# A change to a kernel

A Trainium2 kernel in Tile. Each change is traced through the code before it is run; then its result is given, and at the end why.

## The inputs

From the reference program:

~~~python
D_MODEL = 1024
BATCH = 1
SEQ = 128
DEPTH = 1
DEC_BATCH = 1
DEC_SEQ = 512
PAST_LEN = 128
GRID_W = 64
EPS = 1e-6
CONV_W = 3
N_BRANCH = 4
D_A = 256
H_B = 4
DK_B = 64
DV_B = 64
DQK_B = H_B * DK_B
D_B = H_B * DV_B
HGRN_CHUNK = 32
H_C = 4
HD_C = 64
D_C = H_C * HD_C
NA_ROWS = 8
NA_COLS = 16
NA_QCB = NA_COLS
NA_KCB = 2 * NA_COLS
G_D = 4
D_D = 256
CHUNK_D = 128
D_FF = 2816
IN_SIZES = (D_A, D_A, D_A, DQK_B, DQK_B, DQK_B, D_B, D_B, D_C, D_C, D_C, D_D, D_D)
W_IN = sum(IN_SIZES)
IN_SPLITS = tuple(int(s) for s in np.cumsum(IN_SIZES)[:-1])
kernel_name = 'hybrid_gated_mixers_diffusion_step'
_drawn_inputs = setup_inputs
def setup_inputs(seed: int = 0) -> dict:
    key = jax.random.key(seed)
    ks = jax.random.split(key, 32)
    f32 = jnp.float32
    D = D_MODEL
    def nrm(i, shape, scale):
        return jax.random.normal(ks[i], shape, f32) * scale
    return {
        'x_prompt': nrm(0, (BATCH, SEQ, D), 1.0),
        'x_sample': nrm(1, (DEC_BATCH, DEC_SEQ, D), 1.0),
        'cache_k': nrm(2, (DEC_BATCH, DEPTH, H_C, PAST_LEN, HD_C), 1.0),
        'cache_v': nrm(3, (DEC_BATCH, DEPTH, H_C, PAST_LEN, HD_C), 1.0),
        'state_hgrn': nrm(4, (DEC_BATCH, DEPTH, 2, H_B, DK_B, DV_B), 0.5),
        'c': nrm(5, (DEC_BATCH, D), 1.0),
        'c_ctx': nrm(6, (D,), 1.0),
        'norm1_g': 1.0 + nrm(7, (DEPTH, D), 0.05),
        'norm2_g': 1.0 + nrm(8, (DEPTH, D), 0.05),
        'w_ada': nrm(9, (DEPTH, D, 6 * D), 0.5 * D ** -0.5),
        'b_ada': nrm(10, (DEPTH, 6 * D), 0.01),
        'w_in': nrm(11, (DEPTH, D, W_IN), D ** -0.5),
        'conv_a_w': nrm(12, (DEPTH, CONV_W, D_A), CONV_W ** -0.5),
        'conv_a_b': nrm(13, (DEPTH, D_A), 0.01),
        'hgrn_lb': nrm(14, (DEPTH, 2, DQK_B), 0.5),
        'hgrn_norm_g': 1.0 + nrm(15, (DEPTH, D_B), 0.05),
        'na_rpb': nrm(16, (DEPTH, H_C, 2 * NA_ROWS - 1, 2 * NA_COLS - 1), 0.1),
        'gmlp_norm_g': 1.0 + nrm(17, (DEPTH, D_D), 0.05),
        'gmlp_ws': nrm(18, (DEPTH, G_D, CHUNK_D, CHUNK_D), CHUNK_D ** -0.5),
        'gmlp_b': 1.0 + nrm(19, (DEPTH, G_D, CHUNK_D), 0.05),
        'w_br_a': nrm(20, (DEPTH, D_A, D), D_A ** -0.5),
        'w_br_b': nrm(21, (DEPTH, D_B, D), D_B ** -0.5),
        'w_br_c': nrm(22, (DEPTH, D_C, D), D_C ** -0.5),
        'w_br_d': nrm(23, (DEPTH, D_D, D), D_D ** -0.5),
        'w_gate': nrm(24, (DEPTH, D, N_BRANCH * D), D ** -0.5),
        'b_gate': nrm(25, (DEPTH, N_BRANCH * D), 0.01),
        'w_o': nrm(26, (DEPTH, D, D), D ** -0.5),
        'w_up': nrm(27, (DEPTH, D, 2 * D_FF), D ** -0.5),
        'ffn_conv_w': nrm(28, (DEPTH, CONV_W, 2 * D_FF), CONV_W ** -0.5),
        'ffn_conv_b': nrm(29, (DEPTH, 2 * D_FF), 0.01),
        'w_down': nrm(30, (DEPTH, D_FF, D), D_FF ** -0.5),
        'final_norm_g': 1.0 + nrm(31, (D,), 0.05),
    }
def setup_inputs(seed=0):
    import zlib
    import numpy as np
    out = dict(_drawn_inputs(seed))
    spreads = {}
    factors = {'cache_k': 5.01,
     'cache_v': 4.28,
     'state_hgrn': 8.0,
     'norm2_g': 3.999,
     'b_ada': 3.288,
     'conv_a_b': 47.643,
     'hgrn_norm_g': 8.0,
     'na_rpb': 64.0,
     'gmlp_norm_g': 6.602,
     'gmlp_b': 6.509,
     'b_gate': 8.0,
     'ffn_conv_b': 8.0}
    for name, (base, spread) in spreads.items():
        noise = np.random.default_rng([zlib.crc32(name.encode()), seed]).standard_normal(out[name].shape)
        drawn = base * np.exp(spread * noise) if base else spread * noise
        out[name] = __import__('jax').numpy.asarray(drawn.astype(out[name].dtype))
    for name, factor in factors.items():
        out[name] = (out[name] * factor).astype(out[name].dtype)
    return out
~~~

## The kernel

This version passes the check below. Parts that the changes do not touch are left out, as marked.

~~~python
from contextlib import ExitStack
import numpy as np
import concourse.bass as bass
import concourse.tile as tile
from concourse import mybir
from concourse._compat import with_exitstack
F32 = mybir.dt.float32
F32R = mybir.dt.float32r
U8 = mybir.dt.uint8
AF = mybir.ActivationFunctionType
ALU = mybir.AluOpType
AX = mybir.AxisListType
P = 128
HD = [4, 5, 2.1, 7, 2.2, 1.4, 1.5, 5, 2.0, 2, 11]
OUTS = 1
NPAIR = 22
BRIDGE = 4
LORD = "0 8 w00 w10 w20 1 9 2 10 3 11 w01 w11 w21 4 5 12 13"
BOOT = """
sq0 sq1 sc0a sc0b tu0a scv tu0b xo0a. sc1a sq2 bada tu1a warm24 xo0b xo1a sq3 sc1b lbs tu1b sc2a sq4
sc2b tu2a xo1b tu2b ad0 xo2a. sc3a sc3b xo2b. tu3a sc4a ad8 ev0 wh0a sc4b tu4a xo3a tr0 ev8. xo4a. tr8
rd0 tu4b rd8 md0 wh2a tu3b warm8 md8 xo4b hh0 ad1 wl2a xo3b. ev1 m20HH hm0 m00HH wh1a tr1 ad9 rd1 wl0a
m20LH ev9. m10HH wl1a ad2 tr9 ev2. md1 m00LH rd9 m10LH hl0 ad10 md9 tr2 m00HL ev10 hh1 m10HL rd2 tr10
md2 ad3 rd10 md10 m20HL hh2 hm1 m01LH m21LH m21HH hl1 m11LH ev3. m12HH wh0b m12LH hm2 m21HL wh1b m01HL
wl0b m11HL wh2b m02HH m22HH wl1b m22LH m11HH hl2 ad11 tr3 ev11. wl2b m02LH m02HL m22HL rd3 tr11 md3 adj2
rd11 md11 hh3 m12HL evj2 m01HH trj2 adj6 exp hm3 rdj2 hl3 m23HH m03HH m13LH evj6 m13HL m03HL mdj2 trj6
lb m03LH adj3 rdj6 sig mdj6 m23HL evj3 m13HH trj3 m23LH hh4 rdj3 adj7 mdj3 hh5 m24LH evj7 m04LH trj7
m24HH rdj7 hm4. hm5 m25LH m15HH m05LH mdj7 m05HH w3h m14LH hl5 m04HH m25HH hl4 m15LH hh6 m05HL m25HL w3l
m14HL m04HL hh7 m26HH m16HH hm6 m26LH m06HH hm7. m07LH hl6 m07HH m17HH m27HH hl7 m06HL m06LH m16HL m27HL
# ... lines 30 to 36 stand in the diff
TS = 512
HC = 320
D = 1024
EPS = 1e-6
DFF = 2816
NFF = DFF // P
OFF = dict(ax=0, ab=256, ac=512, q=768, ff=1024, fb=1280, i=1536, g=1792,
           cq=2048, ck=2304, cv=2560, du=2816, dv=3072)
SECTIONS = ["ff", "fb", "q", "i", "g", "dv", "du", "ck", "cq", "cv", "ac", "ax", "ab"]
C_C, C_BADA, C_N1, C_N2 = 0, 16, 64, 72
C_CAW, C_CAB, C_LB, C_HN, C_GN, C_BG = 80, 86, 88, 92, 94, 96
PREV = [(0, 320, 1), (320, 511, 321), (512, 639, 513)]
NEXT = [(1, 320, 0), (320, 512, 319), (513, 640, 512)]
@with_exitstack
def tile_step(ctx: ExitStack, tc: tile.TileContext, a: dict, outs: list, dbg=None):
    nc = tc.nc
    y_prompt, y_sample, o_ck, o_cv, o_st = outs
    PSUM = bass.MemoryType.PSUM
    const = ctx.enter_context(tc.tile_pool(name="const", bufs=1))
    big = ctx.enter_context(tc.tile_pool(name="big", bufs=1))
    wp = ctx.enter_context(tc.tile_pool(name="wp", bufs=3))
    rp = ctx.enter_context(tc.tile_pool(name="rp", bufs=3))
    gp = ctx.enter_context(tc.tile_pool(name="gp", bufs=4))
    dram = ctx.enter_context(tc.tile_pool(name="dram", bufs=1, space=bass.MemoryType.DRAM))
    sp = ctx.enter_context(tc.tile_pool(name="sp", bufs=2))
    psg = ctx.enter_context(tc.tile_pool(name="psg", bufs=2, space=PSUM))
    psm = ctx.enter_context(tc.tile_pool(name="psm", bufs=4, space=PSUM))
    now = [0.0]
    jobs = []
    busy = [False]
    def pe(us):
        now[0] += us
    def step(j):
        try:
            j[0] = now[0] + (next(j[1]) or 0.0) * j[2]
        except StopIteration:
            jobs.remove(j)
    def tick(us):
        now[0] += us
        if busy[0]:
            return
        busy[0] = True
        for j in list(jobs):
            if j[0] <= now[0]:
                step(j)
        busy[0] = False
    def start(gen, delay=0.0, slack=1.0):
        jobs.append([now[0] + delay, gen, slack])
    def drain(done):
        busy[0] = True
        while not done():
            assert jobs
            for j in list(jobs):
                step(j)
            now[0] += 1.0
        busy[0] = False
    cnt = [0]
    def nm(s):
        cnt[0] += 1
        return f"{s}_{cnt[0]}"
    def region(tag, shape, dt=F32):
        return big.tile(shape, dt, tag=tag, name=nm(tag))
    def pm():
        return psm.tile([P, 512], F32, tag="m", name=nm("m"))
    def pg():
        return psg.tile([P, 2, 512], F32, tag="g", name=nm("g"))
    fixed, boot = [False], [True]
    class Ordered:
        def __init__(self, eng, flag=fixed):
            self.eng, self.flag = eng, flag
        def __getattr__(self, name):
            f = getattr(self.eng, name)
            def call(*args, **kw):
                r = f(*args, **kw)
                return tc.keep_in_program_order(r) if self.flag[0] else r
            return call if self.flag[0] or self.flag is fixed else f
    ten, vec, pool = [Ordered(e, boot) for e in (nc.tensor, nc.vector, nc.gpsimd)]
    act, mm = Ordered(nc.scalar, boot).activation, ten.matmul
    ovec, opool, oact = Ordered(nc.vector), Ordered(nc.gpsimd), Ordered(nc.scalar).activation
    def dump(name, ap):
        if dbg is not None and name in dbg:
# ... lines 118 to 157 left out
                wraw[i] = rp.tile([P, 8, P], F32, tag="raw", name=nm("raw"))
# ... lines 159 to 179 left out
    def ada_cols(fs, tag, homes, gap, last):
# ... lines 181 to 191 left out
        for f in fs:
# ... lines 193 to 215 left out
            while "hgrn_out" in R and "hgrn_done" not in R:
# ... lines 217 to 244 left out
        raw = rp.tile([P, kt, P], F32, tag="raw", name=nm("raw"))
# ... lines 246 to 263 left out
        raw = rp.tile([P, nk, nc_], F32, tag="raw", name=nm("raw"))
# ... lines 265 to 296 left out
    R = {}
# ... lines 298 to 357 left out
    def hgrn():
# ... lines 359 to 361 left out
        at = region("MG0", [P, 2, 10, P])
# ... lines 363 to 497 left out
        while "g_done" not in R:
# ... lines 499 to 592 left out
    def attn():
        while "yd" not in R:
# ... lines 595 to 778 left out
    def tok_tile(sec, kh, w):
        if kh == 0:
            g0, g1 = pg(), pg()
            R[sec + "_ps"] = [g0[:, 0, :], g0[:, 1, :], g1[:, 0, :], g1[:, 1, :], pm()]
# ... lines 783 to 860 left out
    def g_operands():
        while "cg" not in R:
# ... lines 863 to 868 left out
        while "ya" not in R:
# ... lines 870 to 878 left out
        for i, x, t, key in ((7, a21, "F", "scores"), (5, a22, "X1", "yc"), (6, a11, "X0", "yc")):
            while key not in R:
# ... lines 881 to 899 left out
        r = [rp.tile([P, 10, P], F32, tag="raw", name=nm("raw"))]
        r.append(region("G", [P, 10, P]) if p_ % 2 else rp.tile([P, 10, P], F32, tag="raw", name=nm("raw")))
# ... lines 902 to 987 left out
            gb = gw[p_, "gt", 1] = gp.tile([P, T], F32, tag="gt", name=nm("gb"))
            gprod(b1, p_, 1, True)
            oact(b3 if q >= 0 else ga[:, 0:HC], b1, AF.Copy)
        if q >= 0:
            g_sig(q, 1, gw[q, "gt", 1], gw[q, "gt", 1])
            g_merge(q, 1, g_branch(q, 1))
            if PAIRS[q] in ((0, 3), (1, 3)):
                n_, t, y = ("yb", "E", ybd) if PAIRS[q][0] == 0 else ("yc", "A", ycd)
                R[n_] = region(t, [P, 2, 2, T], F32R)
                pool.dma_start(R[n_], y)
        if not inner:
            return
        if nx:
            g_a(n, r[n])
        gprod(b3, p_, 2, q < 0)
        if q < 0:
            g_split(3, gx["t3"][0])
            ovec.tensor_tensor(ga[:, 0:HC], b3, ga[:, 0:HC], ALU.add)
        g_sig(p_, 0, ga[:, 0:HC], b3 if q >= 0 else ga[:, 0:HC])
        gprod(b1, p_, 6, False)
        oact(gb[:, 0:HC], b1, AF.Copy)
        if nx:
            g_sums(n, r[n])
        b2 = pm()[:, 0:HC]
        gprod(b2, p_, 5, True)
        if nx:
            g_b(n)
        gprod(b1, p_, 7, False)
        oact(gb[:, HC:T], b1, AF.Copy)
        pb = g_branch(p_, 0)
        ovec.tensor_tensor(gb[:, HC:T], b2, gb[:, HC:T], ALU.subtract)
        if nx:
            g_c(n, r[n])
            if n + 1 < GPAIR:
                r[n + 1] = gp_load(n + 1)
        gprod(b1, p_, 4, False)
        g_sig(p_, 0, ga[:, HC:T], b1)
        gprod(b2, p_, 3, False)
        g_merge(p_, 0, pb)
        ovec.tensor_tensor(gb[:, 0:HC], b2, gb[:, 0:HC], ALU.subtract)
    def g_first(r):
        drain(lambda: "ada39" in R)
        g_a(0, r[0])
        g_sums(0, r[0])
        g_b(0)
        g_c(0, r[0])
        return r
    def g_all(r):
        drain(lambda: "gx3" in R)
        r[1] = gp_load(1)
        fixed[0] = True
        for p_ in range(GPAIR + 1):
            if p_ == GPAIR:
                fixed[0] = False
                for j in range(GATES + 1, GATES + 3):
                    ld[j] = units[j][0]()
                    rd[j] = units[j][1](ld[j])
            g_pair(p_, r)
        for n in range(0, 8, 2):
            mh.append(region(MHT[n // 2], [P, 2, 2, T], F32R))
            x = merged[n // 4][:, n % 4:n % 4 + 2, :]
            act(mh[-1][:, 0], x, AF.Copy)
            vec.tensor_tensor(mh[-1][:, 1], x, mh[-1][:, 0].bitcast(F32), ALU.subtract)
    if GPAIR:
        GATES = len(units)
        units.append((lambda: {0: gp_load(0)}, g_first, g_all))
    x2 = []
    hh = []
    st2 = const.tile([P, 16], F32, name="st2")
    wo = {}
    def wo_tile(nh, kk_, w):
        if (nh, kk_) == (0, 0):
            start(up_early(), 1)
            drain(lambda: "ada39" in R)
            grows["g1"] = gain_load(0, "F")
            xr0 = region("X0", [P, 2560])
            xr1 = region("X1", [P, 2560])
            xr2 = region("G", [P, 1280])
            x2.extend([xr0[:, 0:1024], xr0[:, 1024:2048], xr1[:, 0:1024], xr1[:, 1024:2048],
                       xr2[:, 0:1024]])
            for t in range(5):
                pool.dma_start(x2[t], xsrc[t])
            g0, g1, m0 = pg(), pg(), pm()
            wo["acc"] = [m0, g0[:, 0, :], g1[:, 0, :], g0[:, 1, :], g1[:, 1, :]]
        wo[kk_] = w
        if nh == 1 and kk_ < 3:
            return
        for t in range(5):
            m = pm() if nh == 1 else wo["acc"][t]
            for q in (range(4) if nh == 1 else (kk_,)):
                for k in (2 * q, 2 * q + 1):
                    for i, (hx, hw) in enumerate(((0, 0), (0, 1), (1, 0))):
                        mm(m, mh[k // 2][:, hx, k % 2, t * P:(t + 1) * P], wo[q][:, hw, k % 2, :],
                           start=(k == 0 and i == 0), stop=(k == 7 and i == 2))
                    tick(0.65)
            if kk_ < 3:
                continue
            v = 0 if t < 4 else 1
            tmp = gp.tile([P, 512], F32, tag="gt", name=nm("wt"))
            cs = slice(nh * 512, nh * 512 + 512)
            vec.tensor_tensor(tmp, m, grows["g1"][:, v, cs], ALU.mult)
            xs = x2[t][:, cs]
            vec.tensor_tensor(xs, xs, tmp, ALU.add)
            if nh == 1:
                start(norm2(t))
                tick(0)
    x2d = dram.tile([5, P, D], F32, name="x2d")
    def norm2(t):
        if not hh:
            hh.append(region("XH", [P, 4, 4, HC], F32R))
            hh.append(region("XL0", [P, 2, 4, HC], F32R))
            hh.append(region("C", [P, 2, D]))
            hh.append(region("XL1", [P, 2, 4, HC]))
        nc.sync.dma_start(x2d[t], x2[t])
        xn = hh[2][:, t % 2, :]
        act(xn, x2[t], AF.Square, accum_out=st2[:, t:t + 1])
        rstd(st2[:, 8 + t:9 + t], st2[:, t:t + 1], 1, 1.0 / D)
        vec.tensor_scalar(xn, x2[t], st2[:, 8 + t:9 + t], None, ALU.mult)
        if t == 2:
            hh.append(region("X0", [P, 2, 4, HC]))
        yield HD[3]
        v = 0 if t < 4 else 1
        t0, t1 = t * P, (t + 1) * P
        parts = [(c, max(t0, c * HC) - c * HC, min(t1, (c + 1) * HC) - c * HC, max(t0, c * HC) - t0,
                  min(t1, (c + 1) * HC) - t0) for c in range(2) if max(t0, c * HC) < min(t1, (c + 1) * HC)]
        for q in range(2):
            m = pm()
            for k in range(4):
                ten.transpose(m[:, k * P:(k + 1) * P], xn[:, (q * 4 + k) * P:(q * 4 + k + 1) * P],
                                    ident)
            pe(0.43)
            for (c, c0, c1, i0, i1) in parts:
                f = hh[3 + c][:, q]
                for k in range(4):
                    kk_ = q * 4 + k
                    sc, bi = modt[:, 32 + kk_, v:v + 1], modt[:, 24 + kk_, v:v + 1]
                    if q == 0 or t > 2:
                        act(f[:, k, c0:c1], m[:, k * P + i0:k * P + i1], AF.Identity, scale=sc, bias=bi)
                    else:
                        vec.tensor_scalar(f[:, k, c0:c1], m[:, k * P + i0:k * P + i1], sc, bi,
                                          ALU.mult, ALU.add)
                if c == 0:
                    w = hh[0][:, 2 * q:2 * q + 2]
                elif q == 1:
                    w = hh[1][:, 0:2]
                else:
                    continue
                act(w[:, 0, :, c0:c1], f[:, :, c0:c1], AF.Copy)
                vec.tensor_tensor(w[:, 1, :, c0:c1], f[:, :, c0:c1], w[:, 0, :, c0:c1].bitcast(F32),
                                  ALU.subtract)
        R["n2_%d" % t] = True
    for nh in range(2):
        for kk_ in range(4):
            plain(lambda nh=nh, kk_=kk_: rows(a["w_o"][nh, kk_], 2, 512,
                                              "MG0" if (nh, kk_) == (1, 0) else None),
                  lambda w, nh=nh, kk_=kk_: wo_tile(nh, kk_, w))
    actd = dram.tile([NPAIR, P, T + 1], F32, name="actd")
    fx = {}
    up = {}
    def up_load(p_):
        r = []
        for h in range(2):
            if h == 1 and p_ % 2 == 1:
                r.append(region("G", [P, 2, 4, P]))
            else:
                r.append(rp.tile([P, 2, 4, P], F32, tag="raw", name=nm("raw")))
            nc.sync.dma_start(r[h], a["w_up"][p_, h])
        return r
    def unit(p_, i):
        tag = None if p_ % 2 else ("MG1" if p_ == 0 else "MG0", "E", "C")[i]
        if tag is None:
            return wp.tile([P, 5, 4, P], F32R, tag="w", name=nm("w"))
        return region(tag, [P, 5, 4, P], F32R)
    def up_ah(p_, raw):
        w = up[p_, "A"] = unit(p_, 0)
        oact(w[:, 0:2], raw, AF.Copy)
    def low_dma(w, x):
        oact(w, x, AF.Copy, scale=-1.0)
        opool.dma_start(w, x, accum_op=ALU.add)
    def up_al(p_, raw):
        w = up[p_, "A"]
        ovec.tensor_tensor(w[:, 2:4], raw, w[:, 0:2].bitcast(F32), ALU.subtract)
    def sums(p_):
        if "S" not in fx:
            fx["S"] = region("F", [P, 5, 4, P])
        return fx["S"]
    upd = dram.tile([6, P, 5, 4, P], F32, name="upd")
    def up_early():
        x = region("XH", [P, 5, 8, P])
        ra, r1, r2 = x[:, 0], x[:, 3], x[:, 4]
        r3 = region("XL1", [P, 8, P])
        rb = region("H", [P, 8, P])
        for r, p_, h in ((r2, 2, 0), (r3, 3, 0), (ra, 0, 0), (rb, 0, 1), (r1, 1, 0)):
            nc.sync.dma_start(r, a["w_up"][p_, h].rearrange("p a b c -> p (a b) c"))
        flat = lambda v: v.rearrange("p a b c -> p (a b) c")
        def part(hi, lo, v):
            act(hi, v, AF.Copy)
            vec.tensor_tensor(lo, v, hi.bitcast(F32), ALU.subtract)
        yield UE[0]
        for r, tag, i in ((r2, "XL0", 0), (r3, "C", 1)):
            w = region(tag, [P, 4, 4, P], F32R)
            part(flat(w[:, 0:2]), flat(w[:, 2:4]), r)
            nc.sync.dma_start(upd[i][:, 0:4], w.bitcast(F32))
            yield UE[1]
        for p_, r, tag in ((0, ra, "MG1"), (1, r1, "S0")):
            w = up[p_, "A"] = region(tag, [P, 4, 4, P], F32R)
            part(flat(w[:, 0:2]), flat(w[:, 2:4]), r)
            yield UE[1]
        s = x[:, 1:3].rearrange("p a b c -> p (a b) c")
        q = [s[:, 4 * i:4 * i + 4] for i in range(4)]
        for p_, r, o in ((0, ra, rb), (1, r1, ra)):
            b11, b21, b22, b12 = r[:, 0:4], r[:, 4:8], o[:, 0:4], o[:, 4:8]
            vec.tensor_tensor(q[0], b11, b12, ALU.add)
            vec.tensor_tensor(q[1], q[0], b22, ALU.add)
            vec.tensor_tensor(q[2], b12, b22, ALU.add)
            yield UE[1]
            vec.tensor_tensor(q[3], q[1], b21, ALU.add)
            if p_ == 0:
                nc.sync.dma_start(ra, a["w_up"][1, 1].rearrange("p a b c -> p (a b) c"))
            b, c = [region(t, [P, 5, 4, P], F32R) for t in ("XL1", "XL0")]
            part(flat(b[:, 0:2]), flat(b[:, 2:4]), s[:, 0:8])
            part(b[:, 4], c[:, 4], q[2])
            nc.sync.dma_start(upd[2 + 2 * p_], b.bitcast(F32))
            yield UE[1]
            for i, v in enumerate((q[3], b22)):
                part(c[:, i], c[:, 2 + i], v)
            nc.sync.dma_start(upd[3 + 2 * p_], c.bitcast(F32))
            yield UE[2]
        R["early"] = True
    def up_back(p_, u, w, i, n):
        up[p_, u] = w
        pool.dma_start(w[:, 0:n], upd[i][:, 0:n])
    def up_sums(p_, r, part):
        s = sums(p_)
        (b11, b21), (b22, b12) = [[x[:, i] for i in range(2)] for x in r]
        if part == 0:
            ovec.tensor_tensor(s[:, 0], b11, b12, ALU.add)
            ovec.tensor_tensor(s[:, 1], s[:, 0], b22, ALU.add)
            ovec.tensor_tensor(s[:, 2], b12, b22, ALU.add)
        else:
            ovec.tensor_tensor(s[:, 3 + p_ % 2], s[:, 1], b21, ALU.add)
    def up_b(p_):
        s = sums(p_)
        b = up[p_, "B"] = unit(p_, 1)
        c = up[p_, "C"] = unit(p_, 2)
        oact(b[:, 0:2], s[:, 0:2], AF.Copy)
        oact(b[:, 4], s[:, 2], AF.Copy)
        return b, c
    def up_bl(p_):
        s, b, c = sums(p_), up[p_, "B"], up[p_, "C"]
        ovec.tensor_tensor(b[:, 2:4], s[:, 0:2], b[:, 0:2].bitcast(F32), ALU.subtract)
        ovec.tensor_tensor(c[:, 4], s[:, 2], b[:, 4].bitcast(F32), ALU.subtract)
    def up_c(p_, r):
        c = up[p_, "C"]
        for i, x in enumerate((sums(p_)[:, 3 + p_ % 2], r[1][:, 0])):
            oact(c[:, i], x, AF.Copy)
            low_dma(c[:, 2 + i].rearrange("p b c -> p (b c)"), x.rearrange("p b c -> p (b c)"))
    def prod(o, p_, i, first, part=None):
        u, ih, il = PROD[i]
        wh = up[p_, u][:, ih]
        wl = up[p_, "C" if i == 7 else u][:, il]
        xh_, xl_ = fx["x"][i]
        for k in range(4) if part is not None else ():
            for j, (w, x) in enumerate(((wl, xh_),) if part else ((wh, xh_), (wh, xl_))):
                mm(o, w[:, k, :], x[:, k, :], start=(first and not part and k == 0 and j == 0),
                   stop=(part == 1 and k == 3), skip_group_check=True)
                tick(0.147)
        for k in range(4) if part is None else ():
            for j, (w, x) in enumerate(((wh, xh_), (wh, xl_), (wl, xh_))):
                mm(o, w[:, k, :], x[:, k, :], start=(first and k == 0 and j == 0),
                   stop=(k == 3 and j == 2), skip_group_check=True)
            tick(0.44)
    def up_start(p_):
        if p_ == 2 or p_ == 3:
            up[p_, "b"] = [pm()[:, 0:HC], None]
        else:
            g = pg()
            up[p_, "b"] = [g[:, 0, 0:HC], g[:, 1, 0:HC]]
        if p_ >= BRIDGE:
            prod(up[p_, "b"][0], p_, 1, True)
            first_copy(p_)
        b3 = up[p_, "b3"] = pm()[:, 0:HC]
        if p_ >= BRIDGE:
            prod(b3, p_, 2, True)
        else:
            for part in range(2):
                prod(up[p_, "b"][0], p_, 1, True, part)
                prod(b3, p_, 2, True, part)
        if p_ < BRIDGE - 1:
            first_copy(p_)
            first_sum(p_)
    def first_copy(p_):
        s1 = up[p_, "s1"] = gp.tile([P, HC], F32, tag="gt", name=nm("s1"))
        oact(s1, up[p_, "b"][0], AF.Copy)
    def first_sum(p_):
        ovec.tensor_tensor(ubuf(p_, 0)[:, 1:1 + HC], up[p_, "b3"], up[p_, "s1"], ALU.add)
    UW = 642
    def ubuf(p_, i):
        key = ("MG1", "X0")[i] + "u"
        if key not in fx:
            fx[key] = region(key[:-1], [P, 2560])
            for j in range(4):
                z = fx[key][:, UW * j:UW * j + 1]
                opool.memset(z, 0.0)
                if j < 3:
                    opool.memset(fx[key][:, UW * j + TS + 1:UW * j + TS + 2], 0.0)
        o = UW * (p_ % 3)
# ... lines 1295 to 1426 left out
        for p_ in range(BRIDGE):
# ... lines 1428 to 1437 left out
        for p_ in range(NPAIR + 1):
# ... lines 1439 to 1452 left out
    def actk(nh, k):
        if k < 2:
            if nh == 0:
# ... lines 1456 to 1470 left out
    acc = {}
# ... lines 1472 to 1479 left out
    def down_prep(nh, kk_, pr):
# ... lines 1481 to 1488 left out
        for k in (2 * kk_, 2 * kk_ + 1):
            i = (nh * NFF + k) % 8
            s = fx["s"][i]
            hl = [s[:, 0, :], s[:, 1, :]]
            high = act(hl[0], actk(nh, k), AF.Copy)
            if nh == 0 and kk_ in (1, 2):
                tc.keep_in_program_order(high)
            vec.tensor_tensor(hl[1], actk(nh, k), hl[0].bitcast(F32), ALU.subtract)
            sl.append(hl)
        return w, sl
    def down_tile(nh, kk_, ws):
        if (nh, kk_) == (0, 3):
            x2[0:2] = [x2r("X0")[:, 0:1024], x2r("X0")[:, 1024:2048]]
            x2[4] = x2r("G")[:, 0:1024]
        if (nh, kk_) == (0, 10):
# ... lines 1504 to 1506 left out
        if kk_ == 0:
            if nh == 0:
                g0, g1, m0 = pg(), pg(), pm()
                acc[0] = [g0[:, 0, :], g0[:, 1, :], g1[:, 0, :], g1[:, 1, :], m0]
            else:
                ms = [pm(), pm(), pm()]
                g0, g1 = pg(), pg()
                acc[1] = ms + [g0[:, 0, :], g1[:, 0, :], pm()]
        batch = [ws]
        if nh == 1 and kk_ >= 8:
            acc.setdefault("hold", []).append(ws)
            if kk_ < 10:
                return
            batch = acc["hold"]
        last = kk_ == 10
        for t in range(5):
            halves = ((0, 256), (256, 512)) if nh == 1 and t == 4 else ((0, 512),)
            for c0, c1 in halves:
                for bi, (w, sl) in enumerate(batch):
                    for k in range(2):
                        for i, (hx, hw) in enumerate(((0, 0), (0, 1), (1, 0))):
                            mm(acc[nh][t + c0 // 256][:, 0:c1 - c0], sl[k][hx][:, t * P:(t + 1) * P], w[:, hw, k, c0:c1],
                               start=(kk_ == 0 and k == 0 and i == 0),
                               stop=(last and bi == len(batch) - 1 and k == 1 and i == 2))
                        tick(0.65 * (c1 - c0) / 512)
                if last:
                    down_out(nh, t, c0, c1)
    def down_out(nh, t, c0, c1):
        v = 0 if t < 4 else 1
        cs = slice(nh * 512 + c0, nh * 512 + c1)
        tmp = gp.tile([P, 512], F32, tag="gt", name=nm("dt"))[:, 0:c1 - c0]
        vec.tensor_tensor(tmp, acc[nh][t + c0 // 256][:, 0:c1 - c0], grows["g2"][:, v, cs], ALU.mult)
# ... lines 1539 to 1542 left out
        if nh == 0:
# ... lines 1544 to 1562 left out
    for nh in range(2):
        for kk_ in range(11):
            units.append((lambda nh=nh, kk_=kk_: rows(a["w_down"][nh, kk_], 2, 512, None, False),
                          lambda pr, nh=nh, kk_=kk_: down_prep(nh, kk_, pr),
                          lambda w, nh=nh, kk_=kk_: down_tile(nh, kk_, w)))
# ... lines 1568 to 1834 left out
~~~

## The check

Each version is built for the chip and then run in the instruction-level simulator with its race detector on. The run must end, and the outputs must be finite and agree with the reference within bounds. A version can fail by a data race, a semaphore race, a deadlock, NaN or inf, wrong values, a read of memory that it has not written, or a refusal by the build. The simulator fills memory that was never written with NaN and refuses most reads of bytes that still belong to an earlier tile. Tile gives a tile its slot at its first write; tiles of one tag take their slots in the order in which the code first writes them, while other ready work may be reordered; a deadlock over slots is found when the kernel is built.

## Change 1, to the kernel above

~~~diff
--- before.py
+++ after.py
@@ -30,7 +30,7 @@
 m17LH m07HL m15HL m17HL m16LH m14HH m24HL m26HL m27LH
 """.split()
 WARM = 100
-UE = [5, 3, 9]
+UE = [5, 3, 13]
 NPL = 2
 LOWD = ("ac", "ax", "ab", "d")
 T = 640
~~~

### Trace

1. The diff has one hunk. `UE = [5, 3, 9]` becomes `UE = [5, 3, 13]`, so only `UE[2]` changes. No shape, index, pool, tag, PSUM tile or semaphore line is edited. Indirectly touched: the trace position of the second trip of `up_early` (regions "XL1", "XL0", slices of "XH", `upd[4]`, `upd[5]`) and of `R["early"] = True`.

2. Readers of `UE`. In the printed lines, `UE[2]` appears once, as `yield UE[2]` at the end of `for p_, r, o in ((0, ra, rb), (1, r1, ra))`. `step` uses it as `j[0] = now[0] + (next(j[1]) or 0.0) * j[2]`, with slack 1.0. It is a build-time delay on the clock `now` and adds or removes no instruction.

3. Start time. `start(up_early(), 1)` runs in `wo_tile(0, 0)` at time t0. `drain` ignores `j[0]` and steps every job each round. `g_first` already drained on `"ada39" in R` under `if GPAIR:`, so with gate pairs present this drain makes no round.

4. The wo clock. With nh=0, each call ticks 5×2×0.65 = 6.5, so nh=0 ends at t0+26. Calls (1,0) to (1,2) return without a tick. In (1,3), each t ticks 8×0.65 = 5.2. `start(norm2(0))` therefore comes at 31.2, and the later starts at 36.4, 41.6, 46.8 and 52, plus `pe(0.43)` twice per finished `norm2`. Any ticks in `plain` and `rows` are in left-out lines.

5. The `up_early` clock, rounded up to ticks of 0.65. A delay of 5 costs 5.2 and a delay of 3 costs 3.25.
   - Loads: 1.3.
   - "XL0" part: 6.5. "C" part: 9.75. "MG1": 13.0. "S0": 16.25.
   - Trip 0: 19.5, 22.75, 26.0, the last ending on the first `yield UE[2]`.
   - Old value, 9.1 each: trip 1 at 35.1, 38.35, 41.6, flag near 50.7.
   - New value, 13.0 or 13.65: trip 1 at about 39.0, 42.25, 45.5, flag near 58.5, with `pe` shifts under 2.

6. Does trip 1 cross the retagging in `norm2`? Its first step runs `region("XH")`, `region("XL0")`, `region("C")` and `region("XL1")`, the tags `up_early` uses, in a `bufs=1` pool. By steps 4 and 5, `norm2(0)` at 31.2 would precede trip 1 even at the old value. The new "XH" tile is first written after `yield HD[3]` (7), at about 38.35. The old `x` is still read by `part(c[:, i], c[:, 2 + i], v)` at 41.6. Trip 1's "XL1" tile would also be written between uses of `hh[3]`.

7. That count conflicts with a passing version. `hh[3]` is written for t=0 and again for t=1 and t=2. A second "XL1" tile first written in between would need the one slot while `hh[3]` holds it. The count therefore lacks clock advances or a drain between t0 and `norm2(0)`, and the printed `wo_tile` has none beyond step 4. The unit driver and `rows` are left out (lines 265 to 296 and from 1568), so the absolute times of step 5 cannot be placed against `norm2`. The printed code fixes only relative shifts: trip 1 moves about 4 later and the flag about 8 later. Any segment stepped inside a `drain` does not move.

8. Order inside `up_early`. Trip 0 issues `nc.sync.dma_start(ra, a["w_up"][1, 1]...)` after the reads of `ra[:, 0:4]` and `ra[:, 4:8]`. Trip 1 reads `ra` as `o`. Trip 1 rewrites `q[0..3]` after trip 0's `part` calls read them. A generator resumes in sequence, so a longer yield keeps every one of these pairs in the same trace order, and Tile derives its waits from that order. The Trainium skill's "DMA: Bandwidth & Descriptors" states that a shared queue does not order two DMAs. Here the ordering comes from the tracked tiles, which are unchanged.

9. Readers of `upd`. `up_back` reads `upd[i][:, 0:n]`. Could it be traced before trip 1 writes `upd[4]` and `upd[5]`? `R["early"] = True` follows both writes and the last yield, so a reader gated on that flag still follows them. The callers are left out, and no printed line tests the flag.

10. Neighbours. The interleaved wo work is matmuls into `wo["acc"]` and `pm()`, then `tmp` on tag "gt" and `x2` in "X0", "X1" and "G". Trip 1 uses no PSUM and none of those tags, so its ScalarE and VectorE instructions share no bytes with that work. SBUF size is unchanged.

11. Weighing. No printed line yields a certain fault: instructions, operands and order within the generator are unchanged. The riskiest accesses are trip 1's writes to "XL1" and "XL0" and its reads of "XH", now later relative to the `region` calls in `norm2`. A crossing would most likely appear as a slot deadlock at build. The placement of `R["early"] = True` after the last use is the printed line that guards this, but no wait on it is printed. The forecast is a pass, with deadlock as the main alternative.

Verdict before the run: it passes the check (chance of passing: 66 in 100).

### Result

The version deadlocked.

~~~text
DeadlockException: Deadlock detected!
Tile MG1_596_6492 (needed by I-6493, InstMemset from kernel.py::110) is waiting for a slot of tag 'MG1' of pool 'big' (bufs=1); all of that tag's slots are held by MG1_549_6060.
Tile H_798_9429 (needed by I-9430, InstDMACopy from kernel.py::189) is waiting for a slot of tag 'H' of pool 'big' (bufs=1); all of that tag's slots are held by H_790_9363.
Tile raw_624_6794 (needed by I-6795, InstDMACopy from kernel.py::1154) is waiting for a slot of tag 'raw' of pool 'rp' (bufs=3); all of that tag's slots are held by raw_614_6650, raw_615_6652, raw_619_6695.
Tile C_611_6620 (needed by I-6621, InstDMACopy from kernel.py::1219) is waiting for a slot of tag 'C' of pool 'big' (bufs=1); all of that tag's slots are held by C_568_6204.
Tile XL1_578_6308 (needed by I-6310, InstActivation from kernel.py::1184) is waiting for a slot of tag 'XL1' of pool 'big' (bufs=1); all of that tag's slots are held by XL1_569_6205.
Tile XH_566_6202 (needed by I-6263, InstActivation from kernel.py::1135) is waiting for a slot of tag 'XH' of pool 'big' (bufs=1); all of that tag's slots are held by XH_542_5985.
Tile G_631_6896 (needed by I-6897, InstDMACopy from kernel.py::1154) is waiting for a slot of tag 'G' of pool 'big' (bufs=1); all of that tag's slots are held by G_620_6697.
If the tiles on a line above must be live at the same time, raise bufs= for their tag or give some of them another tag.
  line 1832, in kernel: nc = build(arrays)
  line 1826, in build: with tile.TileContext(nc) as tc:
~~~

## Why change 1 failed

Another version passed the same check. Against the failing version:

~~~diff
--- before.py
+++ after.py
@@ -30,7 +30,7 @@
 m17LH m07HL m15HL m17HL m16LH m14HH m24HL m26HL m27LH
 """.split()
 WARM = 100
-UE = [5, 3, 13]
+UE = [5, 3, 1]
 NPL = 2
 LOWD = ("ac", "ax", "ab", "d")
 T = 640
@@ -1068,7 +1068,7 @@
             for t in range(5):
                 pool.dma_start(x2[t], xsrc[t])
             g0, g1, m0 = pg(), pg(), pm()
-            wo["acc"] = [m0, g0[:, 0, :], g1[:, 0, :], g0[:, 1, :], g1[:, 1, :]]
+            wo["acc"] = [m0, g0[:, 0, :], g0[:, 1, :], g1[:, 0, :], g1[:, 1, :]]
         wo[kk_] = w
         if nh == 1 and kk_ < 3:
             return
@@ -1080,6 +1080,8 @@
                         mm(m, mh[k // 2][:, hx, k % 2, t * P:(t + 1) * P], wo[q][:, hw, k % 2, :],
                            start=(k == 0 and i == 0), stop=(k == 7 and i == 2))
                     tick(0.65)
+            if (nh, kk_, t) == (0, 3, 4):
+                R["half"] = True
             if kk_ < 3:
                 continue
             v = 0 if t < 4 else 1
@@ -1197,10 +1199,12 @@
         q = [s[:, 4 * i:4 * i + 4] for i in range(4)]
         for p_, r, o in ((0, ra, rb), (1, r1, ra)):
             b11, b21, b22, b12 = r[:, 0:4], r[:, 4:8], o[:, 0:4], o[:, 4:8]
+            while p_ and "half" not in R:
+                yield 0.5
             vec.tensor_tensor(q[0], b11, b12, ALU.add)
             vec.tensor_tensor(q[1], q[0], b22, ALU.add)
             vec.tensor_tensor(q[2], b12, b22, ALU.add)
-            yield UE[1]
+            yield UE[1 + p_]
             vec.tensor_tensor(q[3], q[1], b21, ALU.add)
             if p_ == 0:
                 nc.sync.dma_start(ra, a["w_up"][1, 1].rearrange("p a b c -> p (a b) c"))
@@ -1208,7 +1212,7 @@
             part(flat(b[:, 0:2]), flat(b[:, 2:4]), s[:, 0:8])
             part(b[:, 4], c[:, 4], q[2])
             nc.sync.dma_start(upd[2 + 2 * p_], b.bitcast(F32))
-            yield UE[1]
+            yield UE[1 + p_]
             for i, v in enumerate((q[3], b22)):
                 part(c[:, i], c[:, 2 + i], v)
             nc.sync.dma_start(upd[3 + 2 * p_], c.bitcast(F32))
~~~

The rule comes from the message and Tile's allocation: a tag of `big` has one slot, taken in the order of first writes.

With `wo_tile(0, 0)` at 0 and no clock advance in the left-out lines, trip 0 of `up_early` ends at 26.0. `norm2(0)` starts at 31.2 and resumes after `yield HD[3]` on the tick at 38.35.

With 9, trip 1 writes `b` ("XL1") on that same tick. `up_early` stands earlier in `jobs`, so `b` is written before `hh[3]`. That tie protected the passing kernel.

With 13, `hh[3]` (XL1_569) is written first, and `b` (XL1_578) follows at 43.11. Counting `nm` calls on this clock gives the same gap of nine.

- I-6310 writes `b` and needs the slot of XL1_569.
- XL1_569 is read by `act(w[:, 0, :, c0:c1], f[:, :, c0:c1], AF.Copy)`, I-6263, which needs a slot for XH_566.
- XH_542 holds that slot at least until `part(flat(b[:, 0:2]), flat(b[:, 2:4]), s[:, 0:8])` has read it, which is I-6310.

The other waits likely queue behind this cycle.

The passing version sets `UE[2]` to 1 and uses `yield UE[1 + p_]`, which puts trip 1 at 27.3, 28.6 and 29.9, ahead of `norm2(0)`. This removes the cycle, though only by clock margin: the `"half"` gate bounds trip 1 from below, not from above.

On a chip. The build stops while the instructions are being ordered, so no program exists and nothing reaches a chip.

The trace in hindsight. Step 7 went wrong: "The count therefore lacks clock advances or a drain between t0 and `norm2(0)`". The count was sound and agreed with the passing version. Step 6's "Trip 1's "XL1" tile would also be written between uses of `hh[3]`" is false at 9. Steps 5 and 6 put both first writes at 38.35, and the tie went unresolved. `for j in list(jobs)` steps `up_early` first, since `start` appended it first, so `b` takes the slot before `hh[3]`. At 13, step 5's own 39.0 already falls after 38.35, which reverses the order and gives the deadlock. With both `pe(0.43)` calls, the times are 39.86 and 43.11.

The read of the old `x` after the new "XH" write is harmless alone, because that write can wait. Step 11 is also false: the printed `norm2` has no wait on `R["early"]`, so the flag does not guard these tags. Its "No printed line yields a certain fault" fails as well, since the printed `up_early` and `norm2` form the cycle at 13.

To carry over. When a build-time delay changes in a generator that shares `bufs=1` tags with another generator, compare the ticks of each tile's first write for the old and new value, and break ties by job order. If the order on one tag flips, check whether the new holder needs another tag that the waiting instruction must free.
